# A change to a kernel

A Trainium2 kernel in raw Bass. Each change is traced through the code before it is run; then its result is given, and at the end why.

## The inputs

From the reference program:

~~~python
D_MODEL = 1024
BATCH = 1
SEQ = 1024
DEPTH = 1
N_MEM = 256
ATTN_HEADS = 8
ATTN_KV_HEADS = 2
ATTN_HEAD_DIM = 64
ATTN_WIDTH = ATTN_HEADS * ATTN_HEAD_DIM
ATTN_KV_WIDTH = ATTN_KV_HEADS * ATTN_HEAD_DIM
WINDOW = 128
BLOCK = 128
RET_HEADS = 4
RET_HEAD_DIM = 128
RET_WIDTH = RET_HEADS * RET_HEAD_DIM
RET_CHUNK = 128
MIX_WIDTH = ATTN_WIDTH + RET_WIDTH
IN_COLS = ATTN_WIDTH + 2 * ATTN_KV_WIDTH + 4 * RET_WIDTH
XA_HEADS = 4
XA_HEAD_DIM = D_MODEL // XA_HEADS
D_FF = -(-(8 * D_MODEL) // (3 * 256)) * 256
ROPE_THETA = 10000.0
EPS = 1e-6
kernel_name = "hybrid_swa_retention_memxattn_block"
_drawn_inputs = setup_inputs
def setup_inputs(seed: int = 0) -> dict:
    key = jax.random.key(seed)
    ks = jax.random.split(key, 24)
    f32 = jnp.float32
    def w(k, shape, fan_in):
        return jax.random.normal(k, shape, f32) * (fan_in ** -0.5)
    def gain(k, n):
        return 1.0 + 0.05 * jax.random.normal(k, (DEPTH, n), f32)
    base = 1.0 - jnp.exp2(-5.0 - jnp.arange(RET_HEADS, dtype=f32))
    base_logit = jnp.log(base / (1.0 - base))
    return {
        "x": jax.random.normal(ks[0], (BATCH, SEQ, D_MODEL), f32),
        "mem": jax.random.normal(ks[1], (BATCH, N_MEM, D_MODEL), f32),
        "norm_mix_pre": gain(ks[2], D_MODEL),
        "norm_mix_post": gain(ks[3], D_MODEL),
        "w_in": w(ks[4], (DEPTH, D_MODEL, IN_COLS), D_MODEL),
        "attn_sink": 0.5 * jax.random.normal(ks[5], (DEPTH, ATTN_HEADS), f32),
        "attn_out_norm": gain(ks[6], ATTN_WIDTH),
        "ret_decay_fwd": base_logit[None] + 0.1 * jax.random.normal(ks[7], (DEPTH, RET_HEADS), f32),
        "ret_decay_bwd": base_logit[None] + 0.1 * jax.random.normal(ks[8], (DEPTH, RET_HEADS), f32),
        "ret_gn": gain(ks[9], RET_WIDTH),
        "w_out": w(ks[10], (DEPTH, MIX_WIDTH, D_MODEL), MIX_WIDTH),
        "norm_xa_pre": gain(ks[11], D_MODEL),
        "norm_xa_post": gain(ks[12], D_MODEL),
        "norm_mem": gain(ks[13], D_MODEL),
        "xa_wq": w(ks[14], (DEPTH, D_MODEL, D_MODEL), D_MODEL),
        "xa_wkv": w(ks[15], (DEPTH, D_MODEL, 2 * D_MODEL), D_MODEL),
        "xa_wo": w(ks[16], (DEPTH, D_MODEL, D_MODEL), D_MODEL),
        "norm_ffn_pre": gain(ks[17], D_MODEL),
        "norm_ffn_post": gain(ks[18], D_MODEL),
        "ffn_w_gu": w(ks[19], (DEPTH, D_MODEL, 2 * D_FF), D_MODEL),
        "ffn_w_down": w(ks[20], (DEPTH, D_FF, D_MODEL), D_FF),
    }
def setup_inputs(seed=0):
    import zlib
    import numpy as np
    out = dict(_drawn_inputs(seed))
    spreads = {}
    factors = {'attn_sink': 8.0, 'ret_gn': 2.868}
    for name, (base, spread) in spreads.items():
        noise = np.random.default_rng([zlib.crc32(name.encode()), seed]).standard_normal(out[name].shape)
        drawn = base * np.exp(spread * noise) if base else spread * noise
        out[name] = __import__('jax').numpy.asarray(drawn.astype(out[name].dtype))
    for name, factor in factors.items():
        out[name] = (out[name] * factor).astype(out[name].dtype)
    return out
~~~

## The kernel

This version passes the check below. Parts that the changes do not touch are left out, as marked.

~~~python
from contextlib import ExitStack
import concourse.bass as bass
from concourse import mybir
import numpy as np
F32 = mybir.dt.float32
F32R = mybir.dt.float32r
ALU = mybir.AluOpType
ACT = mybir.ActivationFunctionType
AX = mybir.AxisListType
P = 128
D = 1024
S = 1024
NT = S // P
NK = D // P
N_MEM = 256
NM = N_MEM // P
AH, AKV, AD = 8, 2, 64
G = AH // AKV
RH, RD = 4, 128
# ... lines 20 to 23 left out
C_Q, C_K, C_V = 0, AH * AD, AH * AD + AKV * AD
C_RQ = C_V + AKV * AD
C_RK, C_RV, C_RG = C_RQ + RH * RD, C_RQ + 2 * RH * RD, C_RQ + 3 * RH * RD
IN_COLS = C_RG + RH * RD
ZP = 8
ZW = IN_COLS // ZP
# ... lines 30 to 32 left out
RING = 4
FG = 256
NG = DFF // FG
U_Z = 0
U_O = U_Z + ZP * NK
U_KV = U_O + 2 * NK
U_Q = U_KV + 4 * NK
U_XO = U_Q + 2 * NK
U_F = U_XO + 2 * NK
U_END = U_F + NG * (NK + 4)
TURNED = dict(x=0, qk=16, c=42, mem=58, h2=62, k=78, h3=82)
ACT_EV = dict(x=0, z=16, qk=80, c=93, o=109, mem=125, h2=129, kv=145, k=153, q=157, xo=173, h3=189, end=205)
DVE_EV = dict(x=0, qk=16, c=29, mem=45, h2=49, h3=65, end=81)
TILES = dict(z=0, o=56, kv=70, q=74, xo=88, f=102)
ROPE_A = 9 * NT
ROPE_R = ROPE_A + 5 * NT
# ... lines 49 to 81 left out
def build(nc, x, mem, norm_mix_pre, norm_mix_post, w_in, attn_sink, attn_out_norm, ret_decay_fwd,
# ... lines 83 to 85 left out
    with ExitStack() as ctx:
        def sb(name, shape, dt=F32):
            return ctx.enter_context(nc.sbuf_tensor(name, shape, dt))
        def sem(name):
            return ctx.enter_context(nc.semaphore(name))
# ... lines 91 to 98 left out
        ident = sb("ident", [P, P])
# ... lines 100 to 107 left out
        gain_a = sb("gain_a", [P, D])
        gain_b = sb("gain_b", [P, D])
# ... lines 110 to 122 left out
        rstd = sb("rstd", [P, 64])
# ... lines 124 to 133 left out
        H = overlay(
# ... lines 135 to 139 left out
        t_hi, t_lo, qT, kT, rqT, rkT, sm = (H[n] for n in ("t_hi", "t_lo", "qT", "kT", "rqT", "rkT", "sm"))
# ... lines 141 to 162 left out
        z, ropet, rope_a, rope_b, junk_c, qtab, pTw, powers = (
# ... lines 164 to 168 left out
        na, nr = NT * AD // 2, NT * RD // 2
# ... lines 170 to 175 left out
        w_loaded = [sem(f"w_loaded{i}") for i in range(RING)]
        w_rounded = sem("w_rounded")
        mem_rounded = sem("mem_rounded")
        w_split = sem("w_split")
        w_used = sem("w_used")
        tile_done = sem("tile_done")
        turned = sem("turned")
# ... lines 183 to 188 stand in the diff
        ga_in = sem("ga_in")
        gb_in = sem("gb_in")
        mem_in = sem("mem_in")
        pow_in = sem("pow_in")
        x1_in = [sem(f"x1_in{t}") for t in range(NT)]
        set_up = sem("set_up")
# ... lines 195 to 197 left out
        scaled = sem("scaled")
        added = sem("added")
        roped = sem("roped")
        gate_on = sem("gate_on")
        gated = sem("gated")
# ... lines 203 to 208 left out
        w_tr = sem("w_tr")
        w_pa = sem("w_pa")
# ... lines 211 to 213 left out
        w_a = sem("w_a")
# ... lines 215 to 219 left out
        r_scan = sem("r_scan")
        r_y = sem("r_y")
        r_yc = sem("r_yc")
        r_bn = sem("r_bn")
# ... lines 224 to 229 stand in the diff
        x_nrm = sem("x_nrm")
        x_tr = sem("x_tr")
        x_pa = sem("x_pa")
        x_pd = sem("x_pd")
# ... lines 234 to 249 left out
        x_v = x[0].rearrange("(t p) d -> t p d", p=P)
        out_v = out[0].rearrange("(t p) d -> t p d", p=P)
        def rows(v, lo=0, hi=None):
            return v[0:1, :].partition_broadcast(P) if hi is None else v[0:1, lo:hi].partition_broadcast(P)
        def bank(b, n=512):
            return ps[:, b, 0:n]
        def qk_dst(i):
            g, c = i // 2, slice(i % 2 * 512, (i % 2 + 1) * 512)
            if g < G:
                return qT[:, g, c]
            if g == G:
                return kT[:, c]
            g -= G + 1
            return rqT[:, g, c] if g < RH else rkT[:, g - RH, c]
        block = ctx.enter_context(nc.Block())
        @block.sync
        def _(sp):
            def load(u, k, dst, src, first=False):
                if not first:
                    sp.wait_ge(w_split, u + (k - RING + 1))
                sp.dma_start(dst, src).then_inc(w_loaded[k % RING], 16)
# ... lines 271 to 276 stand in the diff
            with sp.Fori(0, 2) as c:
                piece(c * NK + U_O, wout_v, bass.ts(c, 512), 512)
            with sp.Fori(0, 4) as c:
                piece(c * NK + U_KV, wkv_v, bass.ts(c, 512), 512)
            with sp.Fori(0, 2) as c:
                piece(c * NK + U_Q, wq_v, bass.ts(c, 512), 512)
            with sp.Fori(0, 2) as c:
                piece(c * NK + U_XO, wo_v, bass.ts(c, 512), 512)
            def gate_up(u, g):
                for k in range(NK):
                    load(u, k, raw[:, k % RING, :].rearrange("p (two f) -> p two f", two=2),
# ... lines 288 to 300 left out
            for t in range(NT):
                sp.wait_ge(added, 2 * NT + t + 1)
                sp.dma_start(out_v[t], x1[:, t, :]).then_inc(stored, 16)
            sp.wait_ge(stored, 16 * NT)
        @block.gpsimd
        def _(pool):
            def split(u, u0, k, width, first=False, loads=None, hi=w_hi, lo=w_lo, used=None):
                s = k % RING
                w_used_up = u + (k - RING + 1) if used is None else used
                n = 16 * ((u0 + k) // RING + 1)
                pool.wait_ge(w_loaded[s], n if loads is None else loads * 16 + n)
                if not first:
                    pool.wait_ge(w_used, w_used_up)
                nc.gpsimd.tensor_tensor(hi[:, s, 0:width], raw[:, s, 0:width],
                                        zero[:, 0:1].broadcast_to([P, width]), ALU.add).then_inc(w_rounded, 1)
                pool.wait_ge(w_rounded, u + (k + 1 - (4 * NK if u0 >= U_Q else 0)))
                nc.gpsimd.tensor_tensor(lo[:, s, 0:width], raw[:, s, 0:width], hi[:, s, 0:width].bitcast(F32),
                                        ALU.subtract).then_inc(w_split, 1)
            pool.wait_ge(set_up, 1)
            for k in range(NK):
                split(U_Z, U_Z, k, ZW, k < RING)
            with pool.Fori(1, ZP) as c:
                for k in range(NK):
                    split(c * NK + U_Z, U_Z, k, ZW, loads=c * 2)
            pool.wait_ge(gb_in, 32)
            for t in range(NT):
                pool.wait_ge(gate_on, t + 1)
                g = z[:, t, C_RG:C_RG + RH * RD]
                nc.gpsimd.tensor_tensor(g, g, gain_b[:, 512:1024], ALU.mult).then_inc(gated, 1)
            pool.wait_ge(dk_v, 12)
            pool.wait_ge(sc_ready, NT * AH)
            for h in range(RH):
                if h:
                    pool.wait_ge(r_y, NT * h)
                for f in range(2):
# ... lines 336 to 343 stand in the diff
                    split(u0 + NK, u0 + NK, k, 512, hi=w_hi2, lo=w_lo2, used=u0 + RING)
                for k in range(RING, NK):
                    split(u0 + NK, u0 + NK, k, 512, used=u0 + k + 1)
# ... lines 347 to 352 left out
            output_units(U_O)
            add_rows(0)
            with pool.Fori(0, 4) as c:
# ... lines 356 to 365 left out
            for k in range(NK):
                split(U_F, U_F, k, 512)
                if k == RING - 1:
                    pool.wait_ge(turned, TURNED["h3"] + 2 * NT)
# ... lines 370 to 378 left out
        def _(pe):
# ... lines 380 to 402 left out
            def last_piece(u, seen, hi2, lo2):
                for t in range(NT):
                    pe.wait_ge(act_ev, seen + t + 1)
                    for k in range(NK):
                        if t == 0:
                            pe.wait_ge(w_split, u + k + 1)
                        hi, lo = (hi2, lo2) if k < RING else (w_hi, w_lo)
                        last = three(ps[:, t, :], t_hi[:, k, t * P:(t + 1) * P], t_lo[:, k, t * P:(t + 1) * P],
                                     hi[:, k % RING, :], lo[:, k % RING, :], k == 0, k == NK - 1)
# ... lines 412 to 415 left out
            def turn_rows(t, srcs, b, ready, free):
                ready()
                for half in range(2):
                    free(half)
# ... lines 420 to 426 stand in the diff
                          lambda half: pe.wait_ge(dve_ev, 2 * (t - 4) + half + 1) if t >= 4 else None)
            pe.wait_ge(dve_ev, DVE_EV["qk"])
            with pe.Fori(0, ZP) as c:
                product(c * NK + U_Z, NT, ZW,
                        lambda t: pe.wait_ge(act_ev, c * NT + (ACT_EV["z"] - NT + t + 1)),
                        rows_by_weights(t_hi, t_lo, ZW))
# ... lines 433 to 435 left out
            groups += [(lambda t, o=C_RQ + h * RD: z[:, t, o:o + RD], ROPE_R) for h in range(2 * RH)]
            pe.wait_ge(act_ev, ACT_EV["qk"])
            for i in range(2 * len(groups)):
                src, steps = groups[i // 2]
                pe.wait_ge(roped, steps)
                if i >= 8:
                    if i % 2 == 0:
                        pe.wait_ge(act_ev, ACT_EV["qk"] + (i - 8) // 2 + 1)
                    else:
                        pe.wait_ge(dve_ev, DVE_EV["qk"] + (i - 8) // 2 + 1)
                for j in range(4):
                    last = transpose_to(i % 8, j * P, src(4 * (i % 2) + j))
                last.then_inc(turned, 1)
            pe.wait_ge(act_ev, ACT_EV["c"])
            pe.wait_ge(dve_ev, DVE_EV["c"])
# ... lines 451 to 516 left out
            def outputs(h):
                pe.wait_ge(r_qd, 2 * h + 2)
                pe.wait_ge(r_scan, 14 * (h + 1))
                for n in range(NT):
                    if n % 4 == 0:
# ... lines 522 to 524 left out
                        elif n == 0:
                            pe.wait_ge(w_a, NT)
                    o = ps[:, 6 + n // 4, (n % 4) * P:(n % 4 + 1) * P]
                    terms = [(smt[:, n, :], z[:, n, C_RV + h * RD:C_RV + (h + 1) * RD])]
# ... lines 529 to 535 left out
            chunk_products(0)
            for h in range(RH):
                if h + 1 < RH:
                    chunk_products(h + 1)
# ... lines 540 to 546 stand in the diff
            product(U_O, NT, 512, lambda t: pe.wait_ge(act_ev, ACT_EV["o"] - NT + t + 1),
                    rows_by_weights(t_hi, t_lo, 512))
            last_piece(U_O + NK, ACT_EV["o"], w_hi2, w_lo2)
            def turn_tile(stage, n0, t):
                turn_rows(t, lambda j: y[:, t, j * P:(j + 1) * P], 4 + 2 * (t % 2),
                          lambda: pe.wait_ge(scaled, n0 + t + 1),
                          lambda half: pe.wait_ge(dve_ev, DVE_EV[stage] + 2 * (t - 2) + half + 1) if t >= 2 else None)
# ... lines 554 to 566 stand in the diff
                    kt, mt = divmod(4 * i + j, NM)
                    last = transpose_to(i, j * P, kst[:, mt, kt * P:(kt + 1) * P])
                last.then_inc(turned, 1)
            pe.wait_ge(dve_ev, DVE_EV["h3"])
            pe.wait_ge(act_ev, ACT_EV["q"])
            def features_by_rows(k, t):
                s, m, half = k % RING, t // 2, t % 2
                return (w_hi[:, s, m * P:(m + 1) * P], w_lo[:, s, m * P:(m + 1) * P],
                        t_hi[:, k, half * 512:(half + 1) * 512], t_lo[:, k, half * 512:(half + 1) * 512])
            with pe.Fori(0, 2) as c:
                product(c * NK + U_Q, NT, 512,
                        lambda t: pe.wait_ge(act_ev, c * NT + (ACT_EV["q"] - NT + t + 1)),
                        features_by_rows)
            pe.wait_ge(act_ev, ACT_EV["xo"])
# ... lines 581 to 598 left out
            def mem_values(half):
                pe.wait_ge(x_pa, 4 * (half + 1))
                pe.wait_ge(x_pd, 4 * (half + 1))
                for d in range(NK):
# ... lines 603 to 605 left out
                    for mm in range(NM):
                        last = nc.tensor.matmul(ps[:, 6 + d % 2, :], vM[:, mm, d * P:(d + 1) * P], pTx[:, mm, d // 2, :],
                                                start=mm == 0, stop=mm == NM - 1)
# ... lines 609 to 616 left out
            pe.wait_ge(x_lo, 2 * NK)
            pe.wait_ge(x_exp, XH * NT)
            product(U_XO, NT, 512, lambda t: pe.wait_ge(act_ev, ACT_EV["xo"] - NT + t + 1),
                    rows_by_weights(t_hi, t_lo, 512))
# ... lines 621 to 627 stand in the diff
                    s, ch, half, up = k % RING, t // 4, t // 2 % 2, t % 2
                    w = slice(up * FG + ch * P, up * FG + (ch + 1) * P)
                    return (w_hi[:, s, w], w_lo[:, s, w],
                            t_hi[:, k, half * 512:(half + 1) * 512], t_lo[:, k, half * 512:(half + 1) * 512])
                product(u, 8, 512, lambda t: None if seen is None else pe.wait_ge(dve_ev, seen + (t + 1)), operands)
            def down(u, buf, low, free):
                pe.wait_ge(f_low, low)
                for c in range(2):
# ... lines 636 to 639 left out
                    product(u + 2 * c, NT, 512, lambda t: pe.wait_ge(dve_ev, free(c, t)), operands, nk=2, done=f_bank)
            gate_up(U_F)
            pe.wait_ge(dve_ev, F_EV)
# ... lines 643 to 650 left out
            for n in range(2 * NT):
                t, c = divmod(n, 2)
                pe.wait_ge(dve_ev, F_EV + 20 * (NG - 1) + n - 8 + 1)
# ... lines 654 to 661 left out
        def _(act):
            def square_root(i, src, scratch, n, ready):
                ready()
                nc.scalar.activation(scratch, src, ACT.Square, accum_out=ss[:, i:i + 1]).then_inc(summed, 1)
                act.wait_ge(summed, i + 1)
                nc.scalar.activation(rms[:, i:i + 1], ss[:, i:i + 1], ACT.Sqrt, bias=eps[:, 0:1],
                                     scale=1.0 / n).then_inc(rooted, 1)
            def hi_parts(n, dst, col):
                for half in range(2):
                    act.wait_ge(turned, n + half + 1)
                    b = turn_bank(n + half)
                    nc.scalar.activation(dst[:, 4 * half:4 * half + 4, col:col + P],
                                         bank(b).rearrange("p (k i) -> p k i", k=4), ACT.Copy).then_inc(act_ev, 1)
            def tile_ready(stage, c, t, nbanks, u):
                if t < nbanks - 1:
# ... lines 677 to 687 stand in the diff
            act.dma_start(vpow[:, :], value_powers).then_inc(c_in, 16)
            act.dma_start(ropet[:, :], rope_tables).then_inc(rope_in, 16)
# ... lines 690 to 717 stand in the diff
            act.wait_ge(dk_a, 2)
            nc.scalar.activation(dec_t[:, 2, :], dec_t[:, 1, :], ACT.Ln, bias=one[:, 0:1]).then_inc(dk_a, 1)
            act.wait_ge(dk_v, 9)
            nc.scalar.activation(dtab[:, :, :], dtab[:, :, :], ACT.Exp).then_inc(dk_a, 1)
            act.wait_ge(dk_v, 10)
            nc.scalar.activation(vtab[:, :], vtab[:, :], ACT.Exp).then_inc(dk_a, 1)
            nc.scalar.activation(cdec[:, :], lg[:, :], ACT.Exp, scale=float(P)).then_inc(dk_a, 1)
            act.wait_ge(pow_in, 16)
            for h in range(RH):
# ... lines 727 to 732 stand in the diff
                for j in heads:
                    act.wait_ge(w_small, 2 * s + 1)
                    h = g * G + j
                    p = sm[:, s % 2, j, 0:nk]
# ... lines 737 to 743 left out
            def copy_probs(s, j):
# ... lines 745 to 749 left out
                nc.scalar.activation(pTw[:, j, 0:nk], bank(4 + q % 3, nk), ACT.Copy).then_inc(w_pa, 1)
# ... lines 751 to 763 left out
            def decayed_values(h):
                act.wait_ge(r_kv, NT * h) if h else act.wait_ge(w_tr, G * steps)
                for f in range(2):
                    nc.scalar.activation(vdec[:, :, f, :], z[:, :, C_RV + h * RD:C_RV + (h + 1) * RD], ACT.Copy,
                                         scale=vtab[:, f * RH + h:f * RH + h + 1]).then_inc(r_vd, 1)
            decayed_values(0)
# ... lines 770 to 775 stand in the diff
                                         bank(6 + b).rearrange("p (n e) -> p n e", n=4), ACT.Copy).then_inc(r_yc, 1)
            act.wait_ge(r_qd, 2 * RH)
            act.dma_start(mem_t[:, :, :], mem[0].rearrange("(m p) d -> p m d", p=P)).then_inc(mem_in, 16)
# ... lines 779 to 788 stand in the diff
                act.dma_start(x1[:, t, :], x_v[t]).then_inc(x1_in[t], 16)
# ... lines 790 to 796 stand in the diff
                    for t in range(NT):
                        tile_ready(stage, c, t, NT, c * NK + u0)
                        nc.scalar.activation(dst(c, t), bank(t), ACT.Copy).then_inc(act_ev, 1)
            done = 0
            rounds = 0
            def round_units(n):
                nonlocal rounds
                for _ in range(min(n, 4 * NK - rounds)):
                    u, slot = U_KV + rounds, (U_KV + rounds) % RING
                    act.wait_ge(w_loaded[slot], 16 * (u // RING + 1))
                    act.wait_ge(w_used, u - RING + 1)
                    nc.scalar.activation(w_hi[:, slot, :], raw[:, slot, :], ACT.Copy).then_inc(mem_rounded, 1)
                    rounds += 1
            def sums(seq, i0, items, scratch, added0, extra=0):
                for i in items:
# ... lines 812 to 815 left out
                    else:
                        square_root(i0 + i, x1[:, t, :], scratch, D, lambda: act.wait_ge(added, added0 + t + 1))
# ... lines 818 to 822 left out
            def last_piece_out(stage, i0, scr, added0):
                nonlocal done
                u0 = U_O if stage == "o" else U_XO
                for t in range(NT):
                    tile_ready(stage, 0, t, NT, u0)
                    nc.scalar.activation(y[:, t, 0:512], bank(t), ACT.Copy).then_inc(act_ev, 1)
                done = 0
                for t in range(NT):
                    tile_ready(stage, 1, t, NT, u0 + NK)
                    nc.scalar.activation(y[:, t, 512:1024], bank(t), ACT.Copy).then_inc(act_ev, 1)
                    act.wait_ge(act_ev, ACT_EV[stage] + NT + t + 1)
# ... lines 834 to 842 left out
            for c in range(4):
                round_units(4)
                for t in range(NM):
# ... lines 846 to 850 left out
                    nc.scalar.activation(dst[:, t, (c % 2) * 512:(c % 2 + 1) * 512], bank(2 * (c % 2) + t),
                                         ACT.Copy).then_inc(act_ev, 1)
                for t in (2 * c, 2 * c + 1):
                    hi_parts(TURNED["h2"] + 2 * t, t_hi, t * P)
                round_units(NK * (c + 2) - rounds)
            for i in range(4):
                act.wait_ge(turned, TURNED["k"] + i + 1)
                nc.scalar.activation(kM[:, 2 * i:2 * i + 2, :], bank(i).rearrange("p (k m) -> p k m", k=2),
# ... lines 859 to 865 stand in the diff
                act.wait_ge(x_mx, 2 * t + 2)
                if t >= 2:
                    act.wait_ge(x_tr, 2 * (t - 1))
                for h in range(XH):
                    nc.scalar.activation(px[:, t % 2, h, :], ps[:, 2 * (t % 2) + h // 2, (h % 2) * N_MEM:(h % 2 + 1) * N_MEM],
                                         ACT.Exp, bias=wnm[:, t, h:h + 1], scale=X_SCALE,
# ... lines 872 to 884 stand in the diff
                        act.wait_ge(x_pv, NK * half + d + 1)
                        nc.scalar.activation(t_hi[:, d, half * 512:(half + 1) * 512], bank(6 + d % 2),
                                             ACT.Copy).then_inc(x_hi, 1)
            last_piece_out("xo", I_H3, squares, NT)
            for t in range(NT):
                hi_parts(TURNED["h3"] + 2 * t, t_hi, t * P)
# ... lines 891 to 893 left out
            act.dma_start(gain_a[:, :], rows(norm_ffn_post)).then_inc(ga_in, 16)
            def group(g, seen, first=False):
                def silu(p):
# ... lines 897 to 899 left out
                    nc.scalar.activation(gs[:, p, :], bank(2 * p), ACT.Silu).then_inc(f_silu, 1)
                def high(p):
                    act.wait_ge(dve_ev, seen + (p + 1))
                    nc.scalar.activation(f_hi[:, buf, p // 2, (p % 2) * 512:(p % 2 + 1) * 512], gs[:, p, :],
                                         ACT.Copy).then_inc(f_high, 1)
# ... lines 905 to 917 left out
            for t in range(NT):
                square_root(I_END + t, y[:, t, :], squares, D,
                            lambda: act.wait_ge(dve_ev, F_EV + 20 * (NG - 1) + 2 * t + 2))
        @block.vector
        def _(dve):
            def invert(i):
                dve.wait_ge(rooted, i + 1)
                nc.vector.reciprocal(rstd[:, i:i + 1], rms[:, i:i + 1]).then_inc(inverted, 1)
                dve.wait_ge(inverted, i + 1)
            def lo_parts(hi_count, n, hi, lo, col):
                for half in range(2):
                    dve.wait_ge(act_ev, hi_count + half + 1)
                    b = turn_bank(n + half)
                    nc.vector.tensor_tensor(lo[:, 4 * half:4 * half + 4, col:col + P],
                                            bank(b).rearrange("p (k i) -> p k i", k=4),
                                            hi[:, 4 * half:4 * half + 4, col:col + P].bitcast(F32),
                                            ALU.subtract).then_inc(dve_ev, 1)
            nc.vector.memset(zero[:, :], 0.0).then_inc(set_up, 1)
            nc.vector.memset(eps[:, :], EPS).then_inc(set_up, 1)
            nc.vector.memset(one[:, :], 1.0).then_inc(set_up, 1)
            dve.wait_ge(ga_in, 16)
            for t in range(NT):
                invert(t)
                nc.vector.scalar_tensor_tensor(out=z[:, t, 0:D], in0=z[:, t, 0:D], scalar=rstd[:, t:t + 1],
                                               in1=gain_a[:, :], op0=ALU.mult, op1=ALU.mult).then_inc(scaled, 1)
# ... lines 943 to 947 left out
            for c0, c1, d, cos, sin, pieces in ((C_Q, C_V, AD, cos_a, sin_a, 2), (C_RQ, C_RV, RD, cos_r, sin_r, 6)):
# ... lines 949 to 951 left out
                for t in range(NT):
                    dve.wait_ge(act_ev, ACT_EV["z"] + NT * (pieces - 1) + t + 1)
                    if n:
                        dve.wait_ge(roped, n)
# ... lines 956 to 958 left out
                    nc.vector.tensor_tensor(a.rearrange("p h two d -> p (h two) d"),
                                            v.rearrange("p h two d -> p (h two) d"), cb, ALU.mult).then_inc(roped, 1)
                    nc.vector.tensor_tensor(b[:, :, 0, :], v[:, :, 1, :], sb_, ALU.mult).then_inc(roped, 1)
                    nc.vector.tensor_tensor(b[:, :, 1, :], v[:, :, 0, :], sb_, ALU.mult).then_inc(roped, 1)
                    dve.wait_ge(roped, n + 3)
# ... lines 964 to 967 left out
                    for h0, h1, o in outs:
                        nc.vector.tensor_tensor(o[:, :, 0, :], a[:, h0:h1, 0, :], b[:, h0:h1, 0, :],
                                                ALU.subtract).then_inc(roped, 1)
# ... lines 971 to 980 stand in the diff
                                           op0=ALU.min, op1=ALU.subtract).then_inc(dk_v, 1)
            dve.wait_ge(pow_in, 16)
            dve.wait_ge(dk_v, 1)
            for h in range(RH):
                nc.vector.tensor_scalar(dtab[:, h, :], powers[:, P:2 * P], lg[:, RH + h:RH + h + 1], None,
                                        ALU.mult).then_inc(dk_v, 1)
                dve.wait_ge(dk_v, 2 + 2 * h)
                nc.vector.scalar_tensor_tensor(out=dtab[:, h, :], in0=powers[:, 0:P], scalar=lg[:, h:h + 1],
                                               in1=dtab[:, h, :], op0=ALU.mult, op1=ALU.add).then_inc(dk_v, 1)
            nc.vector.tensor_tensor(vtab[:, :], vpow[:, :], lg[:, :], ALU.mult).then_inc(dk_v, 1)
            dve.wait_ge(dk_a, 4)
# ... lines 992 to 997 stand in the diff
                off = P if n == 0 else 0
                for j in range(G):
                    q = G * s + j
# ... lines 1001 to 1004 left out
                    nc.vector.tensor_tensor_reduce(sm[:, s % 2, j, 0:nk], bank(j, nk), band[:, off:off + nk],
# ... lines 1006 to 1008 left out
                nc.vector.scalar_tensor_tensor(out=wnm[:, n, hs], in0=wmx[:, n, hs], scalar=-A_SCALE, in1=nsink[:, hs],
                                               op0=ALU.mult, op1=ALU.min).then_inc(w_small, 1)
                dve.wait_ge(w_small, 2 * s + 1)
                nc.vector.tensor_tensor(wds[:, n, hs], sink[:, hs], wnm[:, n, hs], ALU.add).then_inc(w_small, 1)
            def copy_probs(s, j):
# ... lines 1014 to 1018 left out
                nc.vector.tensor_copy(pTw[:, j, 0:nk], bank(4 + q % 3, nk)).then_inc(w_pd, 1)
# ... lines 1020 to 1023 left out
            for s in range(steps):
# ... lines 1025 to 1028 left out
                if s % AKV == AKV - 1:
# ... lines 1030 to 1036 left out
                    nc.vector.tensor_tensor(z[:, n, C_Q:C_K].rearrange("p (h d) -> p h d", h=AH),
                                            bank(7).rearrange("p (h d) -> p h d", h=AH),
                                            wrd[:, n, :].unsqueeze(2).broadcast_to([P, AH, AD]), ALU.mult).then_inc(w_a, 1)
            def decay_scores(h):
                for b in range(2):
# ... lines 1042 to 1044 left out
                    nc.vector.tensor_tensor(smt[:, 4 * b:4 * b + 4, :], bank(b).rearrange("p (n i) -> p n i", n=4),
                                            dtab[:, h, :].unsqueeze(1).broadcast_to([P, 4, P]), ALU.mult).then_inc(r_sm, 1)
            def recurrences(h):
                k = 14 * h
                for i in range(NT - 1):
                    for f, n in ((0, i), (1, NT - 1 - i)):
# ... lines 1051 to 1055 left out
                        else:
                            dve.wait_ge(r_scan, k - 1)
                            nc.vector.scalar_tensor_tensor(out=dst, in0=states[:, n, f, :],
                                                           scalar=cdec[:, f * RH + h:f * RH + h + 1], in1=prod,
                                                           op0=ALU.mult, op1=ALU.add).then_inc(r_scan, 1)
                        k += 1
            def statistics(h):
                k = 2 * NT * h
                for n in range(NT):
                    dve.wait_ge(r_yc, 2 * h + n // 4 + 1)
                    nc.vector.bn_stats(st6[:, h * NT + n, :], z[:, n, C_RQ + h * RD:C_RQ + (h + 1) * RD]).then_inc(r_bn, 1)
                for n in range(NT):
# ... lines 1068 to 1101 stand in the diff
                invert(2 * NT + m)
                nc.vector.scalar_tensor_tensor(out=mem_t[:, m, :], in0=mem_t[:, m, :],
                                               scalar=rstd[:, 2 * NT + m:2 * NT + m + 1], in1=gain_b[:, :],
                                               op0=ALU.mult, op1=ALU.mult).then_inc(scaled, 1)
            def norm_steps(i0, items, added0, fresh):
                for i in items:
                    kind, t = SEQ[i]
                    invert(i0 + i)
                    r = rstd[:, i0 + i:i0 + i + 1]
                    if kind == "post":
                        after_product(t, r, added0, fresh)
                    else:
                        nc.vector.scalar_tensor_tensor(out=y[:, t, :], in0=x1[:, t, :], scalar=r, in1=gain_b[:, :],
                                                       op0=ALU.mult, op1=ALU.mult).then_inc(scaled, 1)
            posts = 0
            def after_product(t, r, added0, fresh):
                nonlocal posts
                posts += 1
                nc.vector.scalar_tensor_tensor(out=y[:, t, :], in0=y[:, t, :], scalar=r, in1=gain_a[:, :],
                                               op0=ALU.mult, op1=ALU.mult).then_inc(r_post, 1)
            def norm_stage(i0, stage, added0, fresh):
# ... lines 1123 to 1130 left out
                for t in range(stage == "h3", NT):
                    base = H2_HI(t) if stage == "h2" else ACT_EV["h3"] + 2 * t
                    lo_parts(base, TURNED[stage] + 2 * t, t_hi, t_lo, t * P)
            dve.wait_ge(ga_in, 32)
            dve.wait_ge(gb_in, 64)
            norm_stage(I_H2, "h2", 0, True)
            def mem_max(t):
                dve.wait_ge(x_sc, t + 1)
                b = 2 * (t % 2)
                nc.vector.tensor_reduce(wmx[:, t, 0:XH],
                                        ps[:, b:b + 2, :].rearrange("p b (h m) -> p (b h) m", h=2), AX.X,
                                        ALU.max).then_inc(x_mx, 1)
                dve.wait_ge(x_mx, 2 * t + 1)
# ... lines 1144 to 1157 stand in the diff
                nc.vector.tensor_copy(pTx[:, :, 2:4, (t % 4) * P:(t % 4 + 1) * P],
                                      bank(5).rearrange("p (h m i) -> p m h i", h=2, m=2)).then_inc(x_pd, 1)
                if t % 4 == 3:
                    half = t // 4
                    for d in range(NK):
                        dve.wait_ge(x_hi, NK * half + d + 1)
                        c = slice(half * 512, (half + 1) * 512)
                        nc.vector.tensor_tensor(t_lo[:, d, c], bank(6 + d % 2), t_hi[:, d, c].bitcast(F32),
                                                ALU.subtract).then_inc(x_lo, 1)
            dve.wait_ge(ga_in, 48)
            dve.wait_ge(gb_in, 80)
            norm_stage(I_H3, "h3", NT, False)
            def group(g, u):
                def prod(p):
# ... lines 1172 to 1176 left out
                    nc.vector.tensor_tensor(gs[:, p, :], gs[:, p, :], bank(2 * p + 1), ALU.mult).then_inc(dve_ev, 1)
# ... lines 1178 to 1190 left out
            def accumulate(d, u, before):
                for c in range(2):
                    for t in range(NT):
# ... lines 1194 to 1197 left out
                        if c == 0 and t == 0:
                            dve.wait_ge(dve_ev, before)
                        v = y[:, t, c * 512:(c + 1) * 512]
                        nc.vector.tensor_tensor(v, bank(t), v, ALU.add).then_inc(dve_ev, 1)
# ... lines 1202 to 1246 left out
~~~

## The check

Each version is built for the chip and then run in the instruction-level simulator with its race detector on. The run must end, and the outputs must be finite and agree with the reference within bounds. A version can fail by a data race, a semaphore race, a deadlock, NaN or inf, wrong values, a read of memory that it has not written, or a refusal by the build. The simulator fills memory that was never written with NaN and refuses most reads of bytes that still belong to an earlier tile.

## Change 1, to the kernel above

~~~diff
--- before.py
+++ after.py
@@ -183,6 +183,7 @@
         act_ev = sem("act_ev")
         dve_ev = sem("dve_ev")
         x_in = [sem(f"x_in{t}") for t in range(NT)]
+        ident_in = sem("ident_in")
         c_in = sem("c_in")
         band_in = sem("band_in")
         rope_in = sem("rope_in")
@@ -224,6 +225,8 @@
         r_rt = sem("r_rt")
         r_post = sem("r_post")
         r_n = sem("r_n")
+        a_n = sem("a_n")
+        mixed = sem("mixed")
         x_sc = sem("x_sc")
         x_mx = sem("x_mx")
         x_exp = sem("x_exp")
@@ -271,6 +274,10 @@
             def piece(u, view, cols, width, first=False):
                 for k in range(NK):
                     load(u, k, raw[:, k % RING, 0:width], view[k, :, cols], first and k < RING)
+                    if first and k == RING - 1:
+                        for t in range(1, NT):
+                            sp.dma_start(z[:, t, 0:D], x_v[t]).then_inc(x_in[t], 16)
+            sp.dma_start(z[:, 0, 0:D], x_v[0]).then_inc(x_in[0], 16)
             piece(U_Z, win_v, slice(0, ZW), ZW, True)
             with sp.Fori(1, ZP) as c:
                 piece(c * NK + U_Z, win_v, bass.ds(c * ZW, ZW), ZW)
@@ -336,8 +343,14 @@
                     nc.gpsimd.tensor_tensor(qdec[:, f, :, :], rqT[:, h, :].rearrange("p (n i) -> p n i", n=NT),
                                             qtab[:, h, f, :].unsqueeze(1).broadcast_to([P, NT, P]),
                                             ALU.mult).then_inc(r_qd, 1)
+            for k in range(RING):
+                split(U_O, U_O, k, 512)
+            for t in range(NT):
+                pool.wait_ge(r_n, 1 + RH * (t + 1))
+                v = z[:, t, C_RQ:C_RQ + RH * RD]
+                nc.gpsimd.tensor_tensor(v, v, z[:, t, C_RG:C_RG + RH * RD], ALU.mult).then_inc(mixed, 1)
             def output_units(u0):
-                for k in range(NK):
+                for k in range(RING if u0 == U_O else 0, NK):
                     split(u0, u0, k, 512)
                 pool.wait_ge(summed, 2 * NT + NM)
                 for k in range(RING):
@@ -420,7 +433,7 @@
                     for j in range(4):
                         last = transpose_to(b + half, j * P, srcs(4 * half + j))
                     last.then_inc(turned, 1)
-            pe.wait_ge(c_in, 16 * 5)
+            pe.wait_ge(ident_in, 16)
             for t in range(NT):
                 turn_rows(t, lambda j: z[:, t, j * P:(j + 1) * P], 2 * (t % 4),
                           lambda: pe.wait_ge(scaled, t + 1),
@@ -540,7 +553,7 @@
                 outputs(h)
             for t in range(NT):
                 turn_rows(t, lambda j: z[:, t, (C_Q if j < 4 else C_RQ) + (j % 4) * P:][:, 0:P], 2 * (t % 4),
-                          lambda: pe.wait_ge(scaled, NT + t + 1),
+                          lambda: (pe.wait_ge(a_n, t + 1), pe.wait_ge(mixed, t + 1)),
                           lambda half: pe.wait_ge(dve_ev, DVE_EV["c"] + 2 * (t - 4) + half + 1) if t >= 4 else (
                               pe.wait_ge(r_yc, 2 * RH)))
             pe.wait_ge(dve_ev, DVE_EV["mem"])
@@ -554,13 +567,13 @@
             pe.wait_ge(act_ev, ACT_EV["mem"])
             for t in range(NM):
                 turn_rows(t, lambda j: mem_t[:, t, j * P:(j + 1) * P], 4 + 2 * t,
-                          lambda: pe.wait_ge(scaled, 2 * NT + t + 1), lambda half: None)
+                          lambda: pe.wait_ge(scaled, NT + t + 1), lambda half: None)
             pe.wait_ge(dve_ev, DVE_EV["h2"])
             for c in range(4):
                 product(c * NK + U_KV, NM, 512, lambda t: pe.wait_ge(act_ev, kv_seen(c - 2, t)) if c >= 2 else None,
                         rows_by_weights(m_hi, m_lo, 512), b0=2 * (c % 2))
-                turn_tile("h2", 2 * NT + NM, 2 * c)
-                turn_tile("h2", 2 * NT + NM, 2 * c + 1)
+                turn_tile("h2", NT + NM, 2 * c)
+                turn_tile("h2", NT + NM, 2 * c + 1)
             pe.wait_ge(act_ev, kv_seen(3, 1))
             for i in range(4):
                 for j in range(4):
@@ -621,7 +634,7 @@
             last_piece(U_XO + NK, ACT_EV["xo"], w_hi2, w_lo2)
             pe.wait_ge(act_ev, ACT_EV["h3"])
             for t in range(NT):
-                turn_tile("h3", 3 * NT + NM, t)
+                turn_tile("h3", 2 * NT + NM, t)
             pe.wait_ge(dve_ev, DVE_EV["end"])
             def gate_up(u, seen=None):
                 def operands(k, t):
@@ -677,11 +690,14 @@
                     act.wait_ge(tile_done, c * (nbanks - 1) + (TILES[stage] + t + 1))
                 else:
                     act.wait_ge(w_used, u + NK)
-            for t in range(NT):
-                act.dma_start(z[:, t, 0:D], x_v[t]).then_inc(x_in[t], 16)
-                if t == 0:
-                    act.dma_start(gain_a[:, :], rows(norm_mix_pre)).then_inc(ga_in, 16)
-                    act.dma_start(ident[:, :], identity).then_inc(c_in, 16)
+            act.dma_start(gain_a[:, :], rows(norm_mix_pre)).then_inc(ga_in, 16)
+            act.dma_start(ident[:, :], identity).then_inc(ident_in, 16)
+            act.wait_ge(set_up, 3)
+            for t in range(NT):
+                square_root(t, z[:, t, 0:D], z[:, t, D:2 * D], D, lambda: act.wait_ge(x_in[t], 16))
+                if t:
+                    hi_parts(TURNED["x"] + 2 * (t - 1), t_hi, (t - 1) * P)
+            hi_parts(TURNED["x"] + 2 * (NT - 1), t_hi, (NT - 1) * P)
             act.dma_start(sink[:, :], rows(attn_sink)).then_inc(c_in, 16)
             act.dma_start(dec[:, 0:RH], rows(ret_decay_fwd)).then_inc(c_in, 16)
             act.dma_start(dec[:, RH:2 * RH], rows(ret_decay_bwd)).then_inc(c_in, 16)
@@ -690,28 +706,15 @@
             act.dma_start(band[:, :], band_mask).then_inc(band_in, 16)
             act.dma_start(gain_b[:, 0:512], rows(attn_out_norm)).then_inc(gb_in, 16)
             act.dma_start(gain_b[:, 512:1024], rows(ret_gn)).then_inc(gb_in, 16)
-            act.wait_ge(set_up, 3)
-            for t in range(NT):
-                square_root(t, z[:, t, 0:D], z[:, t, D:2 * D], D, lambda: act.wait_ge(x_in[t], 16))
-                if t:
-                    hi_parts(TURNED["x"] + 2 * (t - 1), t_hi, (t - 1) * P)
-            hi_parts(TURNED["x"] + 2 * (NT - 1), t_hi, (NT - 1) * P)
-            with act.Fori(0, ZP) as c:
+            act.wait_ge(scaled, NT)
+            act.dma_start(gain_a[:, :], rows(norm_mix_post)).then_inc(ga_in, 16)
+            with act.Fori(0, ZP - 1) as c:
                 for t in range(NT):
                     tile_ready("z", c, t, NT, c * NK + U_Z)
                     nc.scalar.activation(z[:, t, bass.ds(c * ZW, ZW)], bank(t, ZW), ACT.Copy).then_inc(act_ev, 1)
-            act.wait_ge(scaled, NT)
-            act.dma_start(gain_a[:, :], rows(norm_mix_post)).then_inc(ga_in, 16)
-            act.wait_ge(act_ev, ACT_EV["qk"])
-            for t in range(NT):
-                g = z[:, t, C_RG:C_RG + RH * RD]
-                nc.scalar.activation(g, g, ACT.Silu).then_inc(gate_on, 1)
             act.wait_ge(roped, ROPE_R)
             act.dma_start(powers[:, :], decay_powers).then_inc(pow_in, 16)
-            for i in range(0, 26, 2):
-                act.wait_ge(turned, TURNED["qk"] + i + 1)
-                nc.scalar.activation(qk_dst(i), bank(i % 8), ACT.Copy).then_inc(act_ev, 1)
-            act.wait_ge(c_in, 16 * 5)
+            act.wait_ge(c_in, 16 * 4)
             nc.scalar.activation(dec_t[:, 0, :], dec[:, :], ACT.Abs).then_inc(dk_a, 1)
             act.wait_ge(dk_a, 1)
             nc.scalar.activation(dec_t[:, 1, :], dec_t[:, 0, :], ACT.Exp, scale=-1.0).then_inc(dk_a, 1)
@@ -727,6 +730,18 @@
                 for f in range(2):
                     nc.scalar.activation(qtab[:, h, f, :], powers[:, (2 + f) * P:(3 + f) * P], ACT.Exp,
                                          scale=lg[:, f * RH + h:f * RH + h + 1]).then_inc(dk_a, 1)
+            for t in range(NT):
+                tile_ready("z", ZP - 1, t, NT, (ZP - 1) * NK + U_Z)
+                nc.scalar.activation(z[:, t, (ZP - 1) * ZW:ZP * ZW], bank(t, ZW), ACT.Copy).then_inc(act_ev, 1)
+            for i in range(0, 26, 2):
+                act.wait_ge(turned, TURNED["qk"] + i + 1)
+                nc.scalar.activation(qk_dst(i), bank(i % 8), ACT.Copy).then_inc(act_ev, 1)
+            act.wait_ge(act_ev, ACT_EV["qk"])
+            for t in range(NT):
+                g = z[:, t, C_RG:C_RG + RH * RD]
+                nc.scalar.activation(g, g, ACT.Silu).then_inc(gate_on, 1)
+            act.wait_ge(roped, ROPE_R)
+            act.dma_start(powers[:, :], decay_powers).then_inc(pow_in, 16)
             def exponentials(s, heads):
                 n, g = divmod(s, AKV)
                 nk = width(n)
@@ -770,6 +785,9 @@
             for h in range(RH):
                 if h + 1 < RH:
                     decayed_values(h + 1)
+                if h == 0:
+                    for t in range(NT):
+                        square_root(NT + t, z[:, t, 0:512], junk_c[:, 0:512], 512, lambda: act.wait_ge(w_a, t + 1))
                 for b in range(2):
                     act.wait_ge(r_y, NT * h + 4 * (b + 1))
                     nc.scalar.activation(z[:, 4 * b:4 * b + 4, C_RQ + h * RD:C_RQ + (h + 1) * RD],
@@ -779,10 +797,9 @@
             act.wait_ge(r_bn, 2 * RH * NT)
             nc.scalar.activation(rsd[:, :], mv[:, :, 1], ACT.Sqrt, bias=eps[:, 0:1]).then_inc(r_rt, 1)
             for t in range(NT):
-                square_root(NT + t, z[:, t, 0:512], junk_c[:, 0:512], 512, lambda: act.wait_ge(w_a, t + 1))
-            for t in range(NT):
                 hi_parts(TURNED["c"] + 2 * t, t_hi, t * P)
-            act.wait_ge(scaled, 2 * NT)
+            act.wait_ge(a_n, NT)
+            act.wait_ge(mixed, NT)
             act.wait_ge(turned, TURNED["mem"])
             act.dma_start(gain_b[:, :], rows(norm_mem)).then_inc(gb_in, 16)
             for t in range(NT):
@@ -790,7 +807,7 @@
             for m in range(NM):
                 square_root(2 * NT + m, mem_t[:, m, :], squares, D,
                             lambda: act.wait_ge(mem_in, 16))
-            act.wait_ge(scaled, 2 * NT + NM)
+            act.wait_ge(scaled, NT + NM)
             act.dma_start(gain_b[:, :], rows(norm_xa_pre)).then_inc(gb_in, 16)
             def product_out(stage, u0, dst):
                 with act.Fori(0, 2) as c:
@@ -859,7 +876,7 @@
                                      ACT.Copy).then_inc(act_ev, 1)
             act.wait_ge(added, NT)
             act.dma_start(gain_a[:, :], rows(norm_xa_post)).then_inc(ga_in, 16)
-            act.wait_ge(scaled, 3 * NT + NM)
+            act.wait_ge(scaled, 2 * NT + NM)
             act.dma_start(gain_b[:, :], rows(norm_ffn_pre)).then_inc(gb_in, 16)
             product_out("q", U_Q, lambda c, t: qX[:, bass.ds(c * 4 + t // 2, 1), (t % 2) * 512:(t % 2 + 1) * 512])
             def mem_exp(t):
@@ -872,13 +889,13 @@
                                          accum_out=wrs[:, t, h:h + 1]).then_inc(x_exp, 1)
             mem_exp(0)
             for t in range(NT):
-                if t + 1 < NT:
-                    mem_exp(t + 1)
                 act.wait_ge(x_tr, 2 * t + 1)
                 if t >= 4:
                     act.wait_ge(x_pv, NK)
                 nc.scalar.activation(pTx[:, :, 0:2, (t % 4) * P:(t % 4 + 1) * P],
                                      bank(4).rearrange("p (h m i) -> p m h i", h=2, m=2), ACT.Copy).then_inc(x_pa, 1)
+                if t + 1 < NT:
+                    mem_exp(t + 1)
                 if t % 4 == 3:
                     half = t // 4
                     for d in range(NK):
@@ -971,10 +988,7 @@
                         nc.vector.tensor_tensor(o[:, :, 1, :], a[:, h0:h1, 1, :], b[:, h0:h1, 1, :],
                                                 ALU.add).then_inc(roped, 1)
                     n += 3 + 2 * len(outs)
-            for i in range(1, 26, 2):
-                dve.wait_ge(turned, TURNED["qk"] + i + 1)
-                nc.vector.tensor_copy(qk_dst(i), bank(i % 8)).then_inc(dve_ev, 1)
-            dve.wait_ge(c_in, 16 * 5)
+            dve.wait_ge(c_in, 16 * 4)
             nc.vector.tensor_scalar(nsink[:, :], sink[:, :], -1.0, None, ALU.mult).then_inc(w_den, 1)
             dve.wait_ge(dk_a, 3)
             nc.vector.scalar_tensor_tensor(out=lg[:, :], in0=dec[:, :], scalar=0.0, in1=dec_t[:, 2, :],
@@ -992,6 +1006,9 @@
             nc.vector.tensor_scalar(dtab[:, :, :], dtab[:, :, :], R_SCALE, None, ALU.mult).then_inc(dk_v, 1)
             dve.wait_ge(dk_a, 14)
             nc.vector.tensor_scalar(qtab[:, :, :, :], qtab[:, :, :, :], R_SCALE, None, ALU.mult).then_inc(dk_v, 1)
+            for i in range(1, 26, 2):
+                dve.wait_ge(turned, TURNED["qk"] + i + 1)
+                nc.vector.tensor_copy(qk_dst(i), bank(i % 8)).then_inc(dve_ev, 1)
             def maxima(s):
                 n, g = divmod(s, AKV)
                 nk = width(n)
@@ -1068,34 +1085,29 @@
                     dve.wait_ge(r_bn, k + n + 1)
                     nc.vector.bn_aggr(mv[:, h * NT + n, :], st6[:, h * NT + n, :]).then_inc(r_bn, 1)
             dve.wait_ge(dk_v, 12)
+            dve.wait_ge(gb_in, 32)
             for h in range(RH):
                 decay_scores(h)
                 recurrences(h)
+                for t in range(2 * h, 2 * h + 2):
+                    invert(NT + t)
+                    a = z[:, t, 0:512]
+                    nc.vector.scalar_tensor_tensor(out=a, in0=a, scalar=rstd[:, NT + t:NT + t + 1],
+                                                   in1=gain_b[:, 0:512], op0=ALU.mult, op1=ALU.mult).then_inc(a_n, 1)
                 if h:
                     statistics(h - 1)
             statistics(RH - 1)
             dve.wait_ge(r_rt, 1)
             nc.vector.reciprocal(rrs[:, :], rsd[:, :]).then_inc(r_n, 1)
             dve.wait_ge(r_n, 1)
-            dve.wait_ge(gb_in, 32)
-            k = 1
             for t in range(NT):
                 for h in range(RH):
                     v = z[:, t, C_RQ + h * RD:C_RQ + (h + 1) * RD]
                     i = h * NT + t
                     nc.vector.tensor_scalar(v, v, mv[:, i, 0:1], rrs[:, i:i + 1], ALU.subtract, ALU.mult).then_inc(r_n, 1)
-                k += RH
-                invert(NT + t)
-                a = z[:, t, 0:512]
-                nc.vector.scalar_tensor_tensor(out=a, in0=a, scalar=rstd[:, NT + t:NT + t + 1], in1=gain_b[:, 0:512],
-                                               op0=ALU.mult, op1=ALU.mult).then_inc(r_n, 1)
-                k += 1
-                dve.wait_ge(r_n, k)
-                dve.wait_ge(gated, t + 1)
-                v = z[:, t, C_RQ:C_RQ + RH * RD]
-                nc.vector.tensor_tensor(v, v, z[:, t, C_RG:C_RG + RH * RD], ALU.mult).then_inc(scaled, 1)
-                if t:
-                    lo_parts(ACT_EV["c"] + 2 * (t - 1), TURNED["c"] + 2 * (t - 1), t_hi, t_lo, (t - 1) * P)
+                if t >= 2:
+                    lo_parts(ACT_EV["c"] + 2 * (t - 2), TURNED["c"] + 2 * (t - 2), t_hi, t_lo, (t - 2) * P)
+            lo_parts(ACT_EV["c"] + 2 * (NT - 2), TURNED["c"] + 2 * (NT - 2), t_hi, t_lo, (NT - 2) * P)
             lo_parts(ACT_EV["c"] + 2 * (NT - 1), TURNED["c"] + 2 * (NT - 1), t_hi, t_lo, (NT - 1) * P)
             dve.wait_ge(gb_in, 48)
             for m in range(NM):
@@ -1144,14 +1156,14 @@
                 nc.vector.tensor_scalar(wnm[:, t, 0:XH], wmx[:, t, 0:XH], -X_SCALE, None, ALU.mult).then_inc(x_mx, 1)
             mem_max(0)
             for t in range(NT):
-                if t + 1 < NT:
-                    mem_max(t + 1)
                 dve.wait_ge(x_exp, XH * (t + 1))
                 nc.vector.reciprocal(wrd[:, t, 0:XH], wrs[:, t, 0:XH]).then_inc(x_nrm, 1)
                 dve.wait_ge(x_nrm, 2 * t + 1)
                 nc.vector.tensor_tensor(px[:, t % 2, :, :], px[:, t % 2, :, :],
                                         wrd[:, t, 0:XH].unsqueeze(2).broadcast_to([P, XH, N_MEM]),
                                         ALU.mult).then_inc(x_nrm, 1)
+                if t + 1 < NT:
+                    mem_max(t + 1)
                 dve.wait_ge(x_tr, 2 * t + 2)
                 if t >= 4:
                     dve.wait_ge(x_pv, NK)
~~~

### Trace

1. Hunks, in order.
 - Semaphores `ident_in`, `a_n` and `mixed` are new.
 - SP: `z[:, t, 0:D]` loads on `x_in[t]`, tile 0 first, the rest after four weight loads.
 - Pool: `split(U_O, ...)` for k=0..3, eight products on `mixed`, and `output_units(U_O)` starting at k=4.
 - PE: waits on `ident_in`; `a_n` and `mixed` for stage c; `scaled` thresholds lower by NT.
 - ACT: x stage before the small DMAs; `gain_a` reload before the z loop; z loop of 7 pieces; decay tables; piece 7; qk copies; Silu; a second `powers` DMA.
 - ACT later: attention-norm sums at h=0 into `junk_c`; new waits; `mem_exp(t+1)` after the copy.
 - DVE: `c_in` 64; qk copies after the tables; attention norm on `a_n`; gate product gone; `lo_parts` two tiles behind; `mem_max(t+1)` later.

2. x loads. Each `x_in[t]` gets one DMA of 16. `first and k == RING - 1` is true only at k=3 of the first piece, and issues t=1..7. ACT waits `x_in[t]` before each read. The first four loads wait for nothing, so SP cannot block there. Closed.

3. `c_in` had five DMAs, `ident` among them. Four remain: sink, dec twice, vpow. ACT and DVE wait 64 and PE waits `ident_in` 16. The printed counts agree.

4. Does the ACT reorder deadlock? ZW is 2816/8=352. Rotation of C_RQ..C_RV (768..1792) waits up to 16+40+8=64, the end of piece 5. ACT has drained pieces 0..6 (`act_ev` 72) before it waits `roped` 112. DVE can therefore finish rotating. PE piece 7 waits for 65..72, already due, and fills banks 0..7 meanwhile.
 - DVE gives `dk_v` 1, then 2..9, then 10. ACT gives `dk_a` 3, then 4, 5, 6 and eight qtab entries, 14. DVE waits 3, 4 and 14 in that order and reaches `dk_v` 12 without needing a qk copy.
 - ACT piece 7: `tile_done` 49+t+1 for t=0..6 and `w_used` 56+8=64 for t=7. `act_ev` then reaches 80. PE i=8 waits for 81 and i=9 for `dve_ev` 17, both from first copies already unblocked. Closed.

5. Silu now follows the copies. It reads columns 2304..2815, of pieces 6 and 7, complete at `act_ev` 80. Pool waits `gate_on` t+1. Closed.

6. The two `powers` DMAs. The first is issued after `roped` 112, and both readers wait `pow_in` 16. The second follows Silu: `act.dma_start(powers[:, :], decay_powers).then_inc(pow_in, 16)`.
 - Can it overwrite `powers` under a reader? DVE reads end at `dk_v` 9, for which ACT has waited. ACT's qtab reads are covered by DVE's `dk_a` 14, DVE's copies, PE's `dve_ev` 17 and ACT's wait for later `turned` values. These reads are ordered before it.
 - Can its increment meet a wait meant for the first? Both waits for 16 have passed by then, by the same chain. No semaphore race follows.
 - Who waits for its completion? A direct wait would need `pow_in` 32. The printed waits are `act.wait_ge(pow_in, 16)` and `dve.wait_ge(pow_in, 16)`, both met by the first copy. The Trainium skill's DMA page says that only the full completion count shows the data has landed and that ACT's later instructions or DMAs do not order it. From here no printed line waits for the full count of the second write into `powers`.

7. Does anything later touch those bytes? `powers` is unpacked with `z, ropet, rope_a, rope_b, junk_c, qtab, pTw`, and its load waits for `roped`, so it shares bytes with rotation scratch. z takes 90112 bytes per partition and t_hi plus t_lo 65536. x1 and y take 32768 each, making 221184, above the roughly 208 KiB usable on the SBUF page. So later tensors must lie over this storage. The x1 load also waits for stage c's transposes, which read z.
 - The later stages additionally hold `mem_t`, `kM`, `vM`, `px` and `pTx`, about 48 KiB. The exact offsets are left out; reuse of the 2 KiB of `powers` is strongly indicated, not proved. A later writer there that comes ahead of the `mem_in` wait has no order with the second DMA, since `mixed`, `a_n` and `turned` do not include its completion.

8. `junk_c` is now written at h=0, while Pool still reads `qtab` for h=1..3. Do they overlap? If ropet is 1536 words and rope_a and rope_b are 1024 each, the row sums to 3584; a second row of 512+1024+1536+512 would sum the same with `junk_c` apart from `qtab`. The real layout is left out, so this stays a lesser doubt.

9. Retention cycle. ACT runs `decayed_values(1)` after `r_kv` 8, then sums 8..15 on `w_a` 1..8, already given. DVE runs `recurrences(0)` before `invert(8)`, so PE's use of `r_scan` 14 is not held by the inversion. `summed` and `rooted` run 9..16 in order. DVE takes tiles 2h and 2h+1, all eight over four heads. Closed.

10. Pool `mixed`. `r_n` is 1 for the reciprocal and 4 per tile, so t=0 waits 5, t=3 waits 17 and t=7 waits 33. The gate operand was written by Pool at `gated`, which no printed line now waits for. Every core reads its own partitions, and many later Pool instructions have been waited for by `w_rounded` between, so the write is complete. U_O k=0..3 needs `w_used` 61..64, given by the z products. `output_units(U_O)` continues at k=4, so no unit is lost or doubled.

11. Stage c. DVE at t=2 does the low parts of tile 0, whose `mixed` needs only r_n 5, issued earlier. t=7 handles tile 5, and tiles 6 and 7 follow the loop. PE at t=4 waits for `dve_ev` 30 and 31 from tile 0. No cycle.

12. `scaled`: x 8, memory 10, h2 18, h3 from 18. Waits `NT + t + 1`, `NT + NM` and `2 * NT + NM` agree. The `gain_b` reload waits `a_n` 8 and `mixed` 8, covering its readers.

13. Memory attention. `mem_exp(t+1)` waits `x_mx` 2t+4, which DVE gives after normalising t. That normalising needs only exp of t. Reuse of `px` keeps `x_tr` 2t. Part of PE's sequence is left out; the printed waits form no cycle.

14. Weighing. The counts and cycles close. The standing fault is the repeated `powers` DMA of step 6: no wait asks for its count, `pow_in` 32, while the storage is recycled for later tensors. It would be reported as two unordered writes to SBUF, whatever the real timing. The `junk_c` overlap, if present, would also be an unordered access. The forecast is a data race, with doubt only because the overlay offsets are left out.

Verdict before the run: it fails with a data race (chance of passing: 30 in 100).

### Result

The version failed with a data race.

~~~text
RaceCondition: Single-core race (core 0)
WRITE(pTw) without proper synchronization with prior op WRITE(powers) that updates pow_in to 32, but this WRITE only waited on pow_in >= 16. The prior op is SDMA packets on HWDGE queue of Activation (qActDynamicHW) engines 0,1,2,3,4,5,6,7,8,9,10,11,12,13,14,15 (#12 on engine 0).
Prior Instruction I-6041 : ACT DMACopy wait:S[roped]>=112 out=[dt.float32@powers_set:[[512, 128], [1, 512]]] in=[dt.float32@const_decay_powers_dram_set:[[512, 128], [1, 512]]] queue=qActDynamicHW mode=Copy oob_is_err=True cce_op=AluOpType.bypass single_packet=False ant_dge_precooked=True  update:S[pow_in]+=16
Current Instruction I-6054 : ACT Activation wait:S[w_tr]>=1 out=[dt.float32@pTw_set:[[1536, 128], [1, 256]]] in=[dt.float32@ps_set+2048:[[4096, 128], [1, 256]], 0, 1, 0] func=ActivationFunctionType.Copy  update:S[w_pa]++1
~~~

## Trying a fix

Steps 6 and 7 of the trace found this fault: I-6041 is the second `powers` load, raising `pow_in` from 16 to 32, and I-6054 is ACT's `pTw` copy over the shared bytes. Only 16 was awaited, so the redundant load must go.

~~~diff
--- before.py
+++ after.py
@@ -741,6 +741,4 @@
                 g = z[:, t, C_RG:C_RG + RH * RD]
                 nc.scalar.activation(g, g, ACT.Silu).then_inc(gate_on, 1)
-            act.wait_ge(roped, ROPE_R)
-            act.dma_start(powers[:, :], decay_powers).then_inc(pow_in, 16)
             def exponentials(s, heads):
                 n, g = divmod(s, AKV)
~~~

The first load remains after `roped` 112, and both readers wait for `pow_in` 16, now its final count. The tables need no second copy. Removing it leaves no unobserved write under `pTw`, and the removed wait was already met. The remaining risk is a second fault that this one hid, chiefly `junk_c` written at h=0 while Pool reads `qtab`, whose offsets are left out. A pass is more likely than not. Chance of passing: 80 in 100.

The patched version passed the check.

The run confirms that the second load was the fault and that no other fault the check can find was hidden behind it; the patched version was not run on a chip. The patch cures the fault, since the unobserved write itself is gone. It gives up one redundant copy and a wait already met, and keeps the rest of the change. The forecast's doubt about `junk_c` and `qtab` drew no report.

## Why change 1 failed

The deciding rule is that a write over bytes that a DMA on ACT's queue fills must be ordered, by its own wait or through a chain of waits, after that DMA's completion, which here, before the `pTw` copy, only its full count, `pow_in` 32, would have shown. The Trainium skill's DMA page supports it: landing is known only from the full completion count, and issuing from the same engine is no substitute.

Before the change there was one load, and ACT and DVE waited for its full count before any probabilities were copied.

On a chip the hazard is real too: a late DMA would put decay powers over attention probabilities. How often it would land that late was not run.

The trace in hindsight. The forecast of a data race was right. Step 6 decided it, with the repeated load and a count that nobody awaits. Step 7 rested on left-out overlay lines: it sought the victim among later tensors such as `mem_t` and `kM`, while the message names `pTw`, which step 7 had listed beside `powers`. Its 221184 bytes recount correctly, but do not themselves place anything over `powers`.

Step 8's row sizes were a guess. If its 512 and 1536 words in one row stand for `powers` and `pTw`, the two would lie apart, and the message shows that they share bytes. Its `junk_c` doubt is settled for the simulator: the patched version keeps those sums at `h == 0`, as it keeps the reorders of steps 10 and 13, and passes.

To carry over. When a DMA is moved earlier in a queue, check that the old copy is gone; if it remains, find what proves its completion, such as a wait for its own completion count, direct or through a chain, before its bytes are read for the new data or any tensor sharing them is written.
